# A change to a kernel

A Trainium2 kernel in raw Bass. Each change is traced through the code before it is run; then its result is given, and at the end why.

## The inputs

From the reference program:

~~~python
D_MODEL = 1024
BATCH = 1
SEQ = 1024
DEPTH = 2
DEC_BATCH = 8
DEC_SEQ = 8
PAST_LEN = 8192
PAGE_SIZE = 128
N_HEADS = 4
DQK = D_MODEL // (2 * N_HEADS)
DV = D_MODEL // N_HEADS
QK_WIDTH = N_HEADS * DQK
V_WIDTH = N_HEADS * DV
GATE_RANK = 16
GATE_TAU = 16.0
D_FF = -(-8 * D_MODEL // (3 * 256)) * 256
CHUNK = 64
EPS = 1e-6
FORGET_BIAS = 3.0
N_MLSTM = (DEPTH + 1) // 2
N_GLA = DEPTH // 2
MLSTM_IN = 2 * QK_WIDTH + 2 * V_WIDTH + 2 * N_HEADS
GLA_IN = 2 * QK_WIDTH + 2 * V_WIDTH + GATE_RANK
SPLIT_MAIN = [QK_WIDTH, 2 * QK_WIDTH, 2 * QK_WIDTH + V_WIDTH, 2 * QK_WIDTH + 2 * V_WIDTH]
kernel_name = "hybrid_mlstm_gla_decoder_step"
_drawn_inputs = setup_inputs
def setup_inputs(seed: int = 0) -> dict:
    key = jax.random.key(seed)
    ks = jax.random.split(key, 24)
    f32 = jnp.float32
    nrm = lambda k, shape, s: jax.random.normal(k, shape, f32) * s
    gain = lambda k, shape: 1.0 + nrm(k, shape, 0.05)
    return {
        "x_prompt": nrm(ks[0], (BATCH, SEQ, D_MODEL), 1.0),
        "x_sample": nrm(ks[1], (DEC_BATCH, DEC_SEQ, D_MODEL), 1.0),
        "state_mlstm_C": nrm(ks[2], (N_MLSTM, DEC_BATCH, N_HEADS, DQK, DV), 0.1),
        "state_mlstm_n": nrm(ks[3], (N_MLSTM, DEC_BATCH, N_HEADS, DQK), 0.5),
        "state_mlstm_m": nrm(ks[4], (N_MLSTM, DEC_BATCH, N_HEADS), 1.0),
        "state_gla_S": nrm(ks[5], (N_GLA, DEC_BATCH, N_HEADS, DQK, DV), 0.1),
        "g_pre_mix": gain(ks[6], (DEPTH, D_MODEL)),
        "g_post_mix": gain(ks[7], (DEPTH, D_MODEL)),
        "g_pre_ffn": gain(ks[8], (DEPTH, D_MODEL)),
        "g_post_ffn": gain(ks[9], (DEPTH, D_MODEL)),
        "w_in_mlstm": nrm(ks[10], (N_MLSTM, D_MODEL, MLSTM_IN), D_MODEL ** -0.5),
        "b_i_mlstm": nrm(ks[11], (N_MLSTM, N_HEADS), 0.1),
        "b_f_mlstm": FORGET_BIAS + nrm(ks[12], (N_MLSTM, N_HEADS), 0.5),
        "g_head_mlstm": gain(ks[13], (N_MLSTM, V_WIDTH)),
        "w_out_mlstm": nrm(ks[14], (N_MLSTM, V_WIDTH, D_MODEL), V_WIDTH ** -0.5),
        "w_in_gla": nrm(ks[15], (N_GLA, D_MODEL, GLA_IN), D_MODEL ** -0.5),
        "w_gate2_gla": nrm(ks[16], (N_GLA, GATE_RANK, QK_WIDTH), GATE_RANK ** -0.5),
        "b_gate_gla": nrm(ks[17], (N_GLA, QK_WIDTH), 0.1),
        "g_head_gla": gain(ks[18], (N_GLA, V_WIDTH)),
        "w_out_gla": nrm(ks[19], (N_GLA, V_WIDTH, D_MODEL), V_WIDTH ** -0.5),
        "w_ffn_gate": nrm(ks[20], (DEPTH, D_MODEL, D_FF), D_MODEL ** -0.5),
        "w_ffn_up": nrm(ks[21], (DEPTH, D_MODEL, D_FF), D_MODEL ** -0.5),
        "w_ffn_down": nrm(ks[22], (DEPTH, D_FF, D_MODEL), D_FF ** -0.5),
    }
def setup_inputs(seed=0):
    import zlib
    import numpy as np
    out = dict(_drawn_inputs(seed))
    spreads = {}
    factors = {}
    for name, (base, spread) in spreads.items():
        noise = np.random.default_rng([zlib.crc32(name.encode()), seed]).standard_normal(out[name].shape)
        drawn = base * np.exp(spread * noise) if base else spread * noise
        out[name] = __import__('jax').numpy.asarray(drawn.astype(out[name].dtype))
    for name, factor in factors.items():
        out[name] = (out[name] * factor).astype(out[name].dtype)
    return out
~~~

## The kernel

This version passes the check below. Parts that the changes do not touch are left out, as marked.

~~~python
from contextlib import ExitStack
import numpy as np
import concourse.bass as bass
from concourse import mybir
F32 = mybir.dt.float32
F32R = mybir.dt.float32r
U32 = mybir.dt.uint32
ALU = mybir.AluOpType
ACT = mybir.ActivationFunctionType
P = 128
D = 1024
KD = D // P
# ... lines 13 to 16 left out
L = 128
NC = SEQ // L
H = 4
DV = 256
# ... lines 21 to 45 left out
    def __init__(self, kind, layer, blk, i, j=0):
        self.kind, self.layer, self.blk, self.i, self.j = kind, layer, blk, i, j
# ... lines 48 to 67 left out
class Plan:
    def __init__(self):
        self.units = []
        self.at = {}
# ... lines 72 to 95 left out
        self.at[u.kind, u.layer, u.blk, u.i, u.j] = len(self.units)
# ... lines 97 to 109 left out
    def ffn(self, layer, blk):
        U = lambda kind, i, j=0: Unit(kind, layer, blk, i, j)
        out = [U("G", 0), U("U", 0), U("G", 1), U("U", 1)]
        for b in range(PAIRS - 1):
            if layer == 1 and blk == 1 and b < PAIRS - 2:
                gate = Seven("G")
                up = Seven("U", gate)
# ... lines 117 to 130 left out
        at, n = 0, 0
# ... lines 132 to 198 left out
    def tag(self, unit, *tag):
        self.units[unit].tags.append(tag)
def schedule(plan):
    at, units = plan.at, plan.units
# ... lines 203 to 330 left out
def mlstm(plan, blk, slots):
    tag = plan.tag
    chunks = [c for c in CHUNKS[blk] if c < NC]
    tag(slots[0][0] - (2 - blk), "mload", chunks[0])
    for c, (a, b, d, e) in zip(chunks, slots):
# ... lines 336 to 341 stand in the diff
    if blk:
        tag(e, "ma", NC)
# ... lines 344 to 346 left out
def gla(plan, blk, first, slots):
    tag = plan.tag
    tag(first, "lload", CHUNKS[blk][0])
    for c, u in zip(CHUNKS[blk], slots):
# ... lines 351 to 356 left out
        tag(u + 1, "l1" if c < NC else "l2", c)
        if c < NC:
            tag(u + 2, "l2", c)
            tag(u + 3, "lb", c)
            tag(u + 4, "le", c)
            if c + 1 in CHUNKS[blk]:
                tag(u + 5, "lvt", c + 1)
    if blk:
        return samples(plan, 1, u + 2, "le")
    return u + 5
def samples(plan, layer, u, last):
    tag = plan.tag
    tag(u - layer, "sp", layer, 0)
    at, ends = ((0, 1, 1, 2, 3, 3, 4, 4), (2, 5)) if layer else ((1, 2, 5, 6, 7, 8, 11, 12), (6, 12))
    for j in range(NB):
        tag(u + at[j], "ss", layer, j)
        if j % 4 == 3:
            tag(u + ends[j // 4], "sh", layer, j // 4)
# ... lines 375 to 412 left out
def wait(eng, sem, value):
    if value > 0:
        eng.wait_ge(sem, value)
# ... lines 416 to 419 left out
def memory(nc, ctx):
    g = Program()
    g.ps = ctx.enter_context(nc.psum_tensor("ps", [P, 8, 512], F32))
# ... lines 423 to 425 left out
    base = nc.sbuf_base - REGION
# ... lines 427 to 429 left out
    t_base = nc.sbuf_base
    g.HH[0] = sb("HH0", [P, KD, NT[0]], F32R)
    g.HL[0] = sb("HL0", [P, KD, NT[0]], F32R)
    t_end = nc.sbuf_base
    sb("t_end", [P, 4 * GW[1]])
    g.TH3 = nc.alloc_sbuf_tensor_at("t3_hi", [P, 4, GW[1]], F32R, offset=t_end)
    t_size = 4 * 4 * GW[1] * 4
    g.TH = nc.alloc_sbuf_tensor_at("t_hi", [P, 4, 4, GW[1]], F32R, offset=t_base)
    g.TL = nc.alloc_sbuf_tensor_at("t_lo", [P, 4, 4, GW[1]], F32R, offset=t_base + t_size)
    g.S2H = sb("s2_hi", [P, 512], F32R)
    g.S2L = sb("s2_lo", [P, 512], F32R)
    g.S1H = sb("s1_hi", [P, 512], F32R)
# ... lines 442 to 447 stand in the diff
    g.wlo = sb("w_lo", [P, NW, 1024], F32R)
    g.hh = sb("hid_hi", [P, 2, NT[1]], F32R)
    g.hl = sb("hid_lo", [P, 2, NT[1]], F32R)
    g.E = sb("evicted", [P, 3, NT[1]])
    g.UP = sb("proj_sums", [P, 2, GW[1]])
    g.C = sb("state", [P, H, DV + 1])
    g.ident = sb("ident", [P, P])
    g.ones = sb("ones", [P, P])
    g.avg = sb("avg", [P, P])
    g.avgr = sb("avg_r", [P, P], F32R)
# ... lines 458 to 476 left out
    at = {"n": 0, "m": 0, "l": 0}
    def piece(tag, name, shape, offset=None, dt=F32):
        size = -(-int(np.prod(shape[1:])) * 4 // 32) * 32
        if offset is None:
            offset = at[tag]
            at[tag] += size
        assert offset + size <= REGION, (tag, name, offset + size)
        return nc.alloc_sbuf_tensor_at(f"{tag}_{name}", shape, dt, offset=base + offset)
    n = g.n = Program()
    n.xs = piece("n", "xs", [P, KD, NT[1]])
    g.XR = nc.alloc_sbuf_tensor_at("xs_r", [P, KD, NT[1]], F32R, offset=base)
    g.TP = [nc.alloc_sbuf_tensor_at(f"t{i}_hi", [P, 4, GW[1]], F32R, offset=base + at["n"] + i * 16 * GW[1]) for i in range(3)]
    n.R = piece("n", "rstd", [P, NT[1]])
    n.acc = piece("n", "sum", [P, NT[1]])
    parts = at["n"]
    n.sq = piece("n", "sq", [P, 2, NT[1]])
    n.parts = piece("n", "sum_parts", [P, 2, NT[1]], parts, F32R)
    n.t = piece("n", "normed", [P, 2, NT[1]])
    g.SF = piece("n", "s2_s4", [P, 512])
    g.S4H = piece("n", "s4_hi", [P, 512], dt=F32R)
# ... lines 497 to 506 stand in the diff
    m.KB = piece("m", "k_batch", [TS, 4, P])
    m.CS = piece("m", "sample_state", [P, CRING, 2, DV + 1], at["m"])
    at["m"] += 4 * 2 * (DV + 1) * 4
    m.QK = piece("m", "qk", [P, 2 * H, L])
    vt = at["m"]
    m.VT = piece("m", "vt", [P, 8, L])
    m.AS = piece("m", "sample_scores", [TS, H, P], vt + 64)
    x = g.x = Program()
    x.QK = piece("l", "qkb", [P, 3 * H, L])
# ... lines 516 to 525 stand in the diff
    levels = at["l"]
    x.XL = piece("l", "levels", [P, NLV, H, L])
    x.CS = piece("l", "sample_state", [P, CRING, 2, DV], levels)
    x.QB = piece("l", "q_batch", [P, 4, P], levels + 12288)
    x.KB = piece("l", "k_batch", [TS, 4, P], 0)
    x.AS = piece("l", "sample_scores", [TS, H, P], 2048)
# ... lines 532 to 536 left out
SEMS = (
# ... lines 538 to 543 left out
    "qk_landed", "vt_landed", "u_landed", "wi_landed", "o_landed", "zeroed", "values_landed", "column_turned", "column_copied", "s_ready", "k_turned", "v_turned",
    "masked", "decays", "q_ready", "k_ready", "scores", "k_copied", "v_copied", "num", "kv", "small", "sq_ready",
    "ln_ready", "est", "yn", "state_added", "y_turned", "y_gated", "y_hi", "y_lo",
# ... lines 547 to 553 stand in the diff
    units, norms = plan.units, plan.norms
    s = {name: nc.alloc_semaphore(name) for name in SEMS}
    for name, n in RINGS:
        s[name] = [nc.alloc_semaphore(f"{name}{j}") for j in range(n)]
    every = [x for v in s.values() for x in (v if isinstance(v, list) else [v])]
    ps = g.ps
    M0 = 4
# ... lines 561 to 586 left out
    def TURNS(layer, c):
        return 5 * layer + c - 3
# ... lines 589 to 593 left out
    def gate_part(u, n, low):
# ... lines 595 to 612 left out
    before = None
# ... lines 614 to 632 left out
    def unit(kind, layer, blk, i, j=0):
# ... lines 634 to 690 left out
    with nc.Block() as block:
        @block.sync
        def _(sp):
            def load(n):
                u = units[n]
                wait(sp, s["w_lo"], n - NW + 1)
                if n - NW in sevens:
                    sp.wait_ge(s["sums"], 4 * (sevens[n - NW].g + 1))
                cols = 512 if u.narrow else 1024
                sp.dma_start(g.wst[:, n % NW, 0:cols], weight(u)[:, 0:cols]).then_inc(s["w_landed"][n % NW], 16)
            def xload(n):
# ... lines 702 to 705 left out
                if n == 8:
                    sp.wait_ge(s["t_lo"], 8)
# ... lines 708 to 780 left out
            def m_qkv(c):
# ... lines 782 to 789 left out
                wait(sp, s["v_turned"], TURNS(0, c) - 1)
                sp.dma_start(g.m.VT[:, :, 0:n], g.PT[8:16, :, span(c)].rearrange("m p t -> p m t")
                             ).then_inc(s["vt_landed"], 16)
            def values(layer, c):
                V = (g.x if layer else g.m).V
                wait(sp, s["kv"], NC * layer + c)
                sp.dma_start(V[:, :, 0:DV], g.VD[layer, c].rearrange("t (h v) -> t h v", h=H)
                             ).then_inc(s["values_landed"], 16)
            def m_rows(c):
                n = SIZE(c)
                wait(sp, s["num"], c)
                sp.dma_start(g.m.A[:, :, 0:n], g.UW[0, :, span(c)].partition_broadcast(P)).then_inc(s["u_landed"], 16)
                sp.dma_start(g.m.QW[:, :, 0:n], g.UW[1, :, span(c)].partition_broadcast(P)).then_inc(s["wi_landed"], 16)
# ... lines 803 to 849 left out
            def lload(c):
                blk = BLOCK(c)
                region_free(1, blk)
                if blk:
                    sp.wait_ge(s["prod"], 5 * len(GROUPS))
# ... lines 855 to 858 left out
            def l_o(c):
                if c in (0, 4):
                    landed(1, BLOCK(c), 24)
                if c >= 4:
                    sp.wait_ge(s["v_turned"], TURNS(1, c))
                o_load(c, 1)
            def lb(c):
# ... lines 866 to 875 left out
            def state_out(layer):
                sp.wait_ge(s["state_added"], NC * (layer + 1))
                dst = a["S_prompt" if layer else "C_prompt"].rearrange("l b h d v -> (l b d) h v")
                sp.dma_start(dst, g.C[:, :, 0:DV]).then_inc(s["outs"], 16)
# ... lines 880 to 895 left out
            def le(c):
                if c == NC:
                    state_out(1)
            def l2(c):
                if c == NC:
                    l_o(c)
            def ss(layer, j):
                if j == 0 and layer:
                    sp.wait_ge(s["level_done"], 8 * NC + 4)
                elif j == 0:
                    sp.wait_ge(s["s_ready"], NC + 1)
                    sp.wait_ge(s["k_turned"], NC + 1)
                    sp.wait_ge(s["v_turned"], TURNS(0, NC))
# ... lines 909 to 918 left out
            def sh(layer, half):
# ... lines 920 to 958 left out
        def _(pe):
# ... lines 960 to 1091 left out
            def seven_first(z):
# ... lines 1093 to 1097 left out
                half_product(g.whi[:, a, 0:512], g.wlo[:, a, 0:512], quarter(HH, 0, 0), quarter(HL, 0, 0), X).then_inc(s["prod"], 1)
                pe.wait_ge(s["s_lo"], 3 * z.g + 1)
                if z.first_of:
                    pe.wait_ge(s["t_lo"], z.first_of)
                vacant(z.vacated[1])
                half_product(g.S2H, g.S2L, t_high(z, 2), t_low(z, 2), Y).then_inc(s["prod"], 1)
                pe.wait_ge(s["s_lo"], 3 * z.g + 2)
                vacant(z.vacated[2])
                half_product(g.S1H, g.S1L, t_high(z, 0), t_low(z, 0), Z).then_inc(s["prod"], 1)
                pe.wait_ge(s["w_lo"], z.n + 2)
                pe.wait_ge(s["left_dve"], z.u2)
                half_product(g.whi[:, b, 0:512], g.wlo[:, b, 0:512], t_high(z, 1), t_low(z, 1), Y, False
                             ).then_inc(s["prod"], 1)
            def seven_second(z):
# ... lines 1112 to 1120 left out
                pe.wait_ge(s["s_lo"], 3 * z.g + 3)
                pe.wait_ge(s["left_dve"], z.c22)
                half_product(g.S4H, g.S4L, quarter(HH, 1, 1), quarter(HL, 1, 1), Z, False).then_inc(s["prod"], 1)
# ... lines 1124 to 1182 left out
            def column():
                pe.wait_ge(s["rstd_steps"], 5)
                for c in range(4):
                    mm = pe.matmul(ps[:, M0 + 3, c:c + 1], g.Y[0][0:1, 6, c * L:(c + 1) * L], g.ones[0:1, 0:1],
                                   start=True, stop=True)
                mm.then_inc(s["column_turned"], 1)
            def mgates(blk, j):
# ... lines 1190 to 1203 left out
                pe.matmul(ps[:, M0 + 3, c0 * H:c1 * H], g.ones[0:H, :], g.DD[:, c0:c1, :].rearrange("p c h -> p (c h)"),
# ... lines 1205 to 1222 left out
            def v_turns(c, layer, VT):
                n = SIZE(c)
                pe.wait_ge(s["vt_landed"], 16 * TURNS(layer, c))
                wait(pe, s["y_gated"], 9 * layer + c)
# ... lines 1227 to 1250 stand in the diff
                if c < NC:
                    pe.wait_ge(s["yn"], NC * layer + c + 1)
                    pe.wait_ge(s["state_added"], NC * layer + c + 1)
# ... lines 1254 to 1310 left out
            def l1(c):
                level(c, 0)
                level(c, 1)
                pe.wait_ge(s["k_copied"], NC + 1 + c + 1)
                level(c, 2)
                level(c, 3)
            def l2(c):
                if c < 4:
                    wait(pe, s["y_gated"], 9 + c)
                else:
                    pe.wait_ge(s["v_copied"], TURNS(1, c))
                pe.wait_ge(s["k_copied"], NC + 1 + c + 1)
                for v in range(4, NLV):
                    level(c, v)
                if c < NC:
                    pe.wait_ge(s["merged"], 8 * c + 2)
# ... lines 1327 to 1345 stand in the diff
            def ss(layer, j):
                x = g.x if layer else g.m
# ... lines 1348 to 1350 left out
                if j == 0:
                    pe.wait_ge(s["spread"], layer + 1)
                    pe.wait_ge(s["q_ready"], (9 * layer + NC) + 1)
                    pe.wait_ge(s["v_copied"], TURNS(layer, NC))
                    pe.wait_ge(s["k_copied"], (9 * layer + NC) + 1)
                if j == NB // 2:
                    pe.wait_ge(s["half_yn"], 2 * layer + 1)
                if j == NB - 1 and not layer:
                    for i in range(H):
                        mm = pe.matmul(ps[:, M0, 288 + i * NB:288 + (i + 1) * NB], x.KW[0:TS, i, :], g.bmr[:, 0:NB],
                                       start=True, stop=True)
                    mm.then_inc(s["keys_summed"], 1)
                if j % 2 == 0:
                    for f in range(4):
                        t = slice(32 * f, 32 * f + 32)
                        pe.matmul(out[t, :], x.AS[0:TS, h, t], x.V[0:TS, h, :], start=True, stop=False,
# ... lines 1367 to 1381 left out
                for st in (2 * j, 2 * j + 1):
                    for e in range(2):
                        t = slice(32 * e, 32 * e + 32)
                        mm = pe.matmul(ps[:, M0 + 2 + e, DV * (st % 2):DV * (st % 2 + 1)], x.KB[t, st % 4, :],
                                       x.V[t, h, 0:DV], start=True, stop=True, tile_position=BY_ROWS[e])
# ... lines 1387 to 1399 left out
        def _(act):
# ... lines 1401 to 1405 left out
            def hi(n):
# ... lines 1407 to 1410 left out
                if u.second:
                    act.wait_ge(s["sums"], 4 * u.seven.g + 1)
                if u.narrow:
                    act.activation(gate_part(u, n, 0), gate_columns(u, n), ACT.Copy).then_inc(s["w_hi"], 1)
                    return
                act.activation(g.whi[:, n % NW, :], g.wst[:, n % NW, :], ACT.Copy).then_inc(s["w_hi"], 1)
# ... lines 1417 to 1422 left out
            def s2_s1_high(z):
                act.wait_ge(s["sums"], 4 * z.g + 2)
                wait(act, s["prod"], 5 * (z.g - 1) + 2)
                act.activation(g.S2H[:, :], g.SF[:, :], ACT.Copy).then_inc(s["s_hi"], 1)
                act.wait_ge(s["sums"], 4 * z.g + 3)
                wait(act, s["prod"], 5 * (z.g - 1) + 3)
                act.activation(g.S1H[:, :], g.S1[:, :], ACT.Copy).then_inc(s["s_hi"], 1)
            def s4_high(z):
                act.wait_ge(s["sums"], 4 * z.g + 4)
                wait(act, s["prod"], 5 * z.g)
                act.activation(g.S4H[:, :], g.SF[:, :], ACT.Copy).then_inc(s["s_hi"], 1)
            def first_copy(z):
                act.wait_ge(s["prod"], 5 * z.g + 1)
# ... lines 1436 to 1442 left out
                elif z.gated0:
                    act.wait_ge(s["gated"], z.gated0 - 1)
                act.activation(U3(z), ps[:, z.banks[0], 0:GW[1]], ACT.Copy).then_inc(s["left_act"], 1)
# ... lines 1446 to 1451 left out
            def proj_silu(z, j):
# ... lines 1453 to 1455 left out
                act.activation(E, E, ACT.Silu).then_inc(s["p_silu"], 1)
# ... lines 1457 to 1462 left out
            def second_silu(z):
                act.wait_ge(s["left_dve"], z.c21)
                act.activation(g.E[:, 1, :], g.E[:, 1, :], ACT.Silu).then_inc(s["silu"], 1)
                table["now"] = "silu"
            def third_silu(z):
                act.wait_ge(s["left_dve"], z.c12)
                act.activation(g.E[:, 0, GW[1]:], g.E[:, 0, GW[1]:], ACT.Silu).then_inc(s["silu"], 1)
                table["now"] = "silu"
            def hid_high(z):
                for j, c in enumerate((1, 0)):
                    act.wait_ge(s["left_dve"], z.c11)
                    act.wait_ge(s["gated"], z.gated0 + 2 + j)
                    act.activation(g.hh[:, c, :], g.E[:, c, :], ACT.Copy).then_inc(s["hid_hi_ready"], 1)
# ... lines 1476 to 1508 left out
            def t_half(norm, i):
                act.wait_ge(s["t_sum"], 4 * (norm - 5))
# ... lines 1511 to 1513 left out
                act.activation(out, quarter(g.n.xs, *T_PLACE[i]), ACT.Copy).then_inc(s["t_hi"], 1)
            def evict(n, u):
                b = u.blk
                if u.kind == "P":
# ... lines 1518 to 1525 left out
                    if u.part is not None:
                        for grp, (slot, stored) in zip(u.groups, u.places):
# ... lines 1528 to 1530 left out
                            act.activation(g.E[:, slot, 0:NT[0]], ps[:, grp.bank, :], ACT.Copy).then_inc(s["left_act"], 1)
# ... lines 1532 to 1547 left out
                elif u.kind == "W":
# ... lines 1549 to 1560 left out
                    act.activation(grouped(g.Y[b][:, u.i, :], b), bank(grp.bank, b), ACT.Copy).then_inc(s["left_act"], 1)
# ... lines 1562 to 1574 left out
                elif u.kind == "U":
                    act.wait_ge(s["left_dve"], u.groups[0].ev)
                    act.activation(g.hh[:, u.i % 2, 0:NT[b]], g.E[:, 2, 0:NT[b]], ACT.Copy).then_inc(s["hid_hi_ready"], 1)
# ... lines 1578 to 1601 left out
            def last():
# ... lines 1603 to 1613 left out
                for k, b0 in LAST_BANK.items():
                    act.wait_ge(s["x_met"], k + 1)
                    act.activation(grouped(g.n.xs[:, k, 0:NT[1]], 1), bank(b0, 1), ACT.Copy).then_inc(s["x_summed"], 1)
            def split(n, which):
                N = norms[n]
                i = N.sum1 if which else N.sum0
                if N.part[which] == 0:
                    act.wait_ge(s["consts_first"], 32)
                    act.activation(g.avgr[:, :], g.avg[:, :], ACT.Copy).then_inc(s["avg_ready"], 1)
                act.wait_ge(s["summed"], SUM(i, 8))
                act.activation(sum_part(N.blk, 0), g.n.acc[:, 0:NT[N.blk]], ACT.Copy).then_inc(s["sum_hi"], 1)
# ... lines 1625 to 1631 left out
            def pre(n, k0, k1):
                N = norms[n]
                b = N.blk
                for k in range(k0, k1):
                    act.wait_ge(s["normed"], SUM(N.pre0 - 1, k + 1))
                    act.activation(g.HH[b][:, k, :], normed(N, k), ACT.Copy).then_inc(s["norm_hi"], 1)
# ... lines 1638 to 1669 left out
            def ma(c):
# ... lines 1671 to 1675 left out
                for h in range(H):
                    ins = act.activation(m.A[0:n, h, 0:n], m.A[0:n, h, 0:n], ACT.Exp, bias=nat(c, 0, h))
                ins.then_inc(s["decays"], 1)
                act.wait_ge(s["k_turned"], c + 1)
                wait(act, s["kv"], c)
# ... lines 1681 to 1688 stand in the diff
                    return
                act.wait_ge(s["v_turned"], TURNS(layer, c))
                wait(act, s["kv"], NC * layer + c)
                act.activation(V[0:n, :, 0:DV], ps[0:n, M0:M0 + 2, :].rearrange("p b (h v) -> p (b h) v", h=2), ACT.Copy
                               ).then_inc(s["v_copied"], 1)
# ... lines 1694 to 1709 left out
            def y_high(c, layer):
# ... lines 1711 to 1715 left out
                act.activation(g.HH[b][:, :, AT(c):AT(c) + n], TT[:, :, 0:n], ACT.Copy).then_inc(s["y_hi"], 1)
# ... lines 1717 to 1739 left out
            def la1(c):
# ... lines 1741 to 1744 left out
                wait(act, s["num"], NC + c)
# ... lines 1746 to 1752 left out
                act.activation(x.QW[:, :, 0:n], B, ACT.Exp, scale=ITAU).then_inc(s["eb"], 1)
# ... lines 1754 to 1760 left out
            def la(c):
                x, n = g.x, SIZE(c)
                v_copy(c, 1, x.V)
                act.wait_ge(s["k_turned"], NC + 1 + c + 1)
# ... lines 1765 to 1770 stand in the diff
                for h in range(H):
                    ins = act.activation(x.YN[:, h, :], ps[:, M0 + h // 2, (h % 2) * DV:(h % 2 + 1) * DV], ACT.Square,
                                         accum_out=g.SM[:, 3, h:h + 1])
                ins.then_inc(s["sq_ready"], 1)
                rms(L, 0, H, s["sq_ready"], s["ln_ready"], s["est"], NC + c + 1)
            def le(c):
                y_high(c, 1)
            def sh(layer, half):
# ... lines 1779 to 1791 left out
                ins.then_inc(s["half_sq"], 1)
                rms(P, 2 * half, 2 * half + 2, s["half_sq"], s["half_ln"], s["half_est"], i + 1)
# ... lines 1794 to 1800 stand in the diff
                act.wait_ge(s["x_landed"][k], 16)
                act.activation(g.HH[0][:, k, :], g.n.xs[:, k, 0:NT[0]], ACT.Copy,
# ... lines 1803 to 1830 left out
        def _(dve):
            def lo(n):
                dve.wait_ge(s["w_hi"], n + 1)
                u = units[n]
                if u.narrow:
                    dve.tensor_tensor(gate_part(u, n, 1), gate_columns(u, n), gate_part(u, n, 0).bitcast(F32),
                                      ALU.subtract).then_inc(s["w_lo"], 1)
                    return
                dve.tensor_tensor(g.wlo[:, n % NW, :], g.wst[:, n % NW, :], g.whi[:, n % NW, :].bitcast(F32),
                                  ALU.subtract).then_inc(s["w_lo"], 1)
# ... lines 1841 to 1851 left out
            def summed(z, j):
                dve.wait_ge(s["sums"], 4 * z.g + j)
            def s3_s2(z):
# ... lines 1855 to 1857 left out
                dve.tensor_tensor(stage(n + 1, 0), stage(n, 0), stage(n + 1, 0), ALU.subtract).then_inc(s["sums"], 1)
                summed(z, 1)
                wait(dve, s["s_lo"], 3 * z.g)
                dve.tensor_tensor(g.SF[:, :], stage(n + 1, 1), stage(n + 1, 0), ALU.subtract).then_inc(s["sums"], 1)
            def s1_sum(z):
                summed(z, 2)
                wait(dve, s["prod"], 5 * (z.g - 1) + 3)
                dve.tensor_tensor(g.S1[:, :], g.SF[:, :], stage(z.n, 0), ALU.add).then_inc(s["sums"], 1)
            def s4_sum(z):
                summed(z, 3)
                dve.wait_ge(s["s_lo"], 3 * z.g + 1)
                dve.tensor_tensor(g.SF[:, :], stage(z.n, 1), g.SF[:, :], ALU.subtract).then_inc(s["sums"], 1)
            def s_low(z, j):
                dve.wait_ge(s["s_hi"], 3 * z.g + j + 1)
                hi, lo, full = ((g.S2H, g.S2L, g.SF), (g.S1H, g.S1L, g.S1), (g.S4H, g.S4L, g.SF))[j]
                dve.tensor_tensor(lo[:, :], full[:, :], hi[:, :].bitcast(F32), ALU.subtract).then_inc(s["s_lo"], 1)
            def add_to(out, bank, u):
                return dve.tensor_tensor(out, ps[:, bank, 0:GW[1]], u, ALU.add).then_inc(s["left_dve"], 1)
            def u2_sum(z):
                dve.wait_ge(s["prod"], 5 * z.g + 2)
# ... lines 1878 to 1882 left out
                else:
                    wait(dve, s["gated"], z.gated0)
# ... lines 1885 to 1889 left out
            def u3_c22(z):
                dve.wait_ge(s["prod"], 5 * z.g + 4)
# ... lines 1892 to 1895 left out
                wait(dve, s["gated"], z.gated0)
                add_to(g.UC[:, :] if z.kind == "U" else second_tile(z)[:, GW[1]:], z.banks[2], U3(z))
            def gain(z, j):
                v = z.a if j else z.b
                dve.wait_ge(s["p_silu"], z.opened0 + 1 + j)
# ... lines 1901 to 1913 left out
            def c12(z):
                dve.wait_ge(s["prod"], 5 * z.g + 5)
# ... lines 1916 to 1920 left out
            def gate(z):
                for E, up, silu, left in ((g.E[:, 1, GW[1]:], g.UC[:, :], 1, z.c22), (g.E[:, 1, 0:GW[1]], U3(z), 1, z.c21),
                                          (g.E[:, 0, GW[1]:], U2(z), 2, z.c12)):
                    dve.wait_ge(s["silu"], z.mate.silu0 + silu)
                    dve.wait_ge(s["left_dve"], left)
                    dve.tensor_tensor(E, up, E, ALU.mult).then_inc(s["gated"], 1)
# ... lines 1927 to 2000 left out
            def t_sum(norm, i):
# ... lines 2002 to 2004 left out
                wait(dve, s["t_sum"], 4 * (norm - 6) + i)
                x = g.n.xs
                dve.tensor_tensor(quarter(x, *out), quarter(x, *a), quarter(x, *b), ALU.subtract).then_inc(s["t_sum"], 1)
            def t_half(norm, i):
                dve.wait_ge(s["t_hi"], 4 * (norm - 6) + i + 1)
                x = quarter(g.n.xs, *T_PLACE[i])
                if norm == 7:
                    dve.tensor_tensor(g.TL[:, i], x, g.TH[:, i].bitcast(F32), ALU.subtract).then_inc(s["t_lo"], 1)
                    return
                high = g.TP[i] if i < 3 else g.TH3
                dve.tensor_tensor(quarter(g.XR, *T_PLACE[i]), x, high[:, :, :].bitcast(F32), ALU.subtract
                                  ).then_inc(s["t_lo"], 1)
            def evict(n, u):
# ... lines 2018 to 2050 left out
                elif u.kind == "U":
# ... lines 2052 to 2055 left out
                    if gate.seven:
                        dve.wait_ge(s["left_act"], gate.seven.c11)
                        dve.wait_ge(s["silu"], gate.seven.silu0 + 2 - u.i % 2)
# ... lines 2059 to 2064 left out
                    dve.tensor_tensor(g.hl[:, u.i % 2, 0:NT[b]], pr, g.hh[:, u.i % 2, 0:NT[b]].bitcast(F32),
                                      ALU.subtract).then_inc(s["hid_lo_ready"], 1)
# ... lines 2067 to 2090 left out
            def split(n, which):
                N = norms[n]
                dve.wait_ge(s["sum_hi"], N.part[which] + 1)
                dve.tensor_tensor(sum_part(N.blk, 1), g.n.acc[:, 0:NT[N.blk]], sum_part(N.blk, 0).bitcast(F32),
                                  ALU.subtract).then_inc(s["sum_lo"], 1)
# ... lines 2096 to 2148 left out
            def pre(n, k0, k1):
# ... lines 2150 to 2154 left out
                def low(k):
                    dve.wait_ge(s["norm_hi"], SUM(N.pre0, k + 1))
                    dve.tensor_tensor(g.HL[b][:, k, :], normed(N, k), g.HH[b][:, k, :].bitcast(F32),
                                      ALU.subtract).then_inc(s["norm_lo"], 1)
# ... lines 2159 to 2169 left out
            def mgates(blk, j):
# ... lines 2171 to 2215 left out
                elif j == 2:
# ... lines 2217 to 2220 left out
                    step(dve.tensor_tensor(U, T1, M, ALU.subtract))
                    step(dve.tensor_tensor(I, I, T1, ALU.subtract))
# ... lines 2223 to 2244 left out
                    if blk:
                        ins = dve.tensor_copy(g.NAT[0:TS, NC:NC + 1, 0:H], nat[0:TS, NC:NC + 1, 0:H])
                    ins.then_inc(s["nat_copied"], 1)
# ... lines 2248 to 2253 stand in the diff
                mask = g.mask if c < NC else g.mask8
                dve.wait_ge(s["u_landed"], 16 * (c + 1))
                dve.tensor_tensor(A, A, mask[:, :].unsqueeze(1).to_broadcast([n, H, n]), ALU.add).then_inc(s["masked"], 1)
                dve.wait_ge(s["wi_landed"], 16 * (c + 1))
                dve.wait_ge(s["qk_landed"], 16 * (c + 1))
                dve.tensor_tensor(m.QW[:, :, 0:n], m.QK[:, 0:H, 0:n], m.QW[:, :, 0:n], ALU.mult).then_inc(s["q_ready"], 1)
# ... lines 2260 to 2265 stand in the diff
                dve.wait_ge(sem, base + 1)
                dve.scalar_tensor_tensor(SM(1), SM(0), -1.0, SM(0), ALU.mult, ALU.max).then_inc(sem, 1)
                dve.wait_ge(sem, base + 2)
# ... lines 2269 to 2271 left out
            def mb(c):
                m = g.m
                dve.wait_ge(s["num"], c + 1)
# ... lines 2275 to 2291 left out
            def md(c):
                dve.wait_ge(s["kv"], c + 1)
                for h in range(H):
                    if c == 0:
                        ins = dve.tensor_copy(g.C[:, h, :], ps[:, M0 + h, 0:DV + 1])
                        continue
                    ins = dve.scalar_tensor_tensor(g.C[:, h, :], g.C[:, h, :], g.DEC[:, c, h:h + 1],
                                                   ps[:, M0 + h, 0:DV + 1], ALU.mult, ALU.add)
                ins.then_inc(s["state_added"], 1)
            def y_gate(c, layer):
# ... lines 2302 to 2314 left out
                dve.tensor_tensor(g.HL[b][:, :, AT(c):AT(c) + n], TT, g.HH[b][:, :, AT(c):AT(c) + n].bitcast(F32),
                                  ALU.subtract).then_inc(s["y_lo"], 1)
            def me(c):
                y_gate(c, 0)
            def lgate(blk, h):
# ... lines 2320 to 2327 left out
                dve.tensor_tensor(Y[:, 2, :], Y[:, 2, :], Y[:, 1, :], ALU.subtract).then_inc(s["b_summed"], 1)
# ... lines 2329 to 2338 left out
            def level_args(c, v0, v1):
                x, n = g.x, SIZE(c)
                B = x.QK[:, 2 * H:3 * H, 0:n]
                for v in range(v0, v1):
# ... lines 2343 to 2348 left out
                    dve.tensor_tensor(halves(X, w, 1), halves(B, w, 1), mid, ALU.subtract).then_inc(s["args"], 1)
# ... lines 2350 to 2360 left out
            def la1(c):
# ... lines 2362 to 2364 left out
                if c in (0, 4, NC):
                    wait(dve, s["num"], NC + c)
                    dve.memset(x.A[:, :, :], 0.0).then_inc(s["cleared"], 1)
# ... lines 2368 to 2378 left out
            def la2(c):
# ... lines 2380 to 2385 left out
                dve.tensor_tensor(x.QW[:, :, 0:n], x.QW[:, :, 0:n], q, ALU.mult).then_inc(s["q_ready"], 1)
# ... lines 2387 to 2390 left out
            def merge(c, v0, v1):
                x, n = g.x, SIZE(c)
                A = x.A[0:n, :, 0:n]
                for v in range(v0, v1):
# ... lines 2395 to 2399 left out
                    wait(dve, s["num"], NC + c)
                    wait(dve, s["merged"], i + v)
                    b, at = LEVEL_BANK[v]
                    if v < NLV:
# ... lines 2404 to 2406 left out
                        dve.copy_predicated(halves(A, w, 1), mask.unsqueeze(1).to_broadcast(shape),
                                            ps[0:n, M0 + b, at:at + H * m].rearrange("p (h b t) -> p h b t", h=H, t=w)
                                            ).then_inc(s["merged"], 1)
                    else:
                        mask = g.lmask[0:n, NLV * L // 2:NLV * L // 2 + n]
                        dve.copy_predicated(A, mask.unsqueeze(1).to_broadcast([n, H, n]),
                                            ps[0:n, M0 + b, 0:H * n].rearrange("p (h t) -> p h t", h=H)
                                            ).then_inc(s["merged"], 1)
# ... lines 2415 to 2423 stand in the diff
                for h in range(H):
                    if c == 0:
                        ins = dve.tensor_copy(g.C[:, h, 0:DV], ps[:, M0 + 2 + h // 2, (h % 2) * DV:(h % 2 + 1) * DV])
                        continue
                    ins = dve.scalar_tensor_tensor(g.C[:, h, 0:DV], g.C[:, h, 0:DV], g.EBL[:, c % 2, h:h + 1],
# ... lines 2429 to 2445 left out
            def le(c):
# ... lines 2447 to 2449 left out
            def prepare(layer, j):
                x = g.x if layer else g.m
                if j == 0:
                    wait(dve, s["q_ready"], 9 * layer + NC + 1)
                    wait(dve, s["k_copied"], 9 * layer + NC + 1)
                    wait(dve, s["v_turned"], TURNS(layer, NC))
                    wait(dve, s["merged"] if layer else s["scores"], 8 * NC + 4 if layer else NC + 1)
# ... lines 2457 to 2459 left out
                    dve.tensor_copy(x.AS[:, :, :].rearrange("p h (f u) -> p h f u", f=4)[:, :, :, 0:16],
                                    x.A[0:TS, :, 0:TS].rearrange("p h (f u) -> p h f u", f=4)).then_inc(s["spread"], 1)
                for st in (2 * j, 2 * j + 1):
# ... lines 2463 to 2470 left out
                    dve.tensor_copy(x.QB[:, st % 4, :].rearrange("p (e u) -> p e u", e=2)[:, :, at:at + DS],
                                    batches(x.QW[:, h, 0:TS], r)).then_inc(s["qb"], 1)
# ... lines 2473 to 2476 left out
            def ss(layer, j):
                x = g.x if layer else g.m
                if j + 1 < NB:
                    prepare(layer, j + 1)
# ... lines 2481 to 2491 left out
            def sh(layer, half):
# ... lines 2493 to 2497 left out
                else:
# ... lines 2499 to 2503 left out
                    if half:
                        dve.wait_ge(s["state_added"], NC)
                        dve.tensor_copy(g.NS[:, NB * H:].unsqueeze(2), g.C[:, :, DV:DV + 1]).then_inc(s["n_saved"], 1)
# ... lines 2507 to 2514 left out
                                            None, ALU.mult)
                ins.then_inc(s["half_yn"], 1)
# ... lines 2517 to 2523 stand in the diff
            for k in range(KD):
                dve.wait_ge(s["x_landed"][k], 16)
                dve.wait_ge(s["norm_hi"], k + 1)
                j = norms[0].pre + k
                dve.scalar_tensor_tensor(g.HL[0][:, k, :], g.n.xs[:, k, 0:NT[0]], g.vec[:, j:j + 1],
                                         g.HH[0][:, k, :].bitcast(F32), ALU.mult, ALU.subtract).then_inc(s["norm_lo"], 1)
# ... lines 2530 to 2581 left out
    after = np.where(s <= l, 0.0, NEG).astype(f)
# ... lines 2583 to 2605 left out
        for at, part in copies(gates):
# ... lines 2607 to 2655 left out
~~~

## The check

Each version is built for the chip and then run in the instruction-level simulator with its race detector on. The run must end, and the outputs must be finite and agree with the reference within bounds. A version can fail by a data race, a semaphore race, a deadlock, NaN or inf, wrong values, a read of memory that it has not written, or a refusal by the build. The simulator fills memory that was never written with NaN and refuses most reads of bytes that still belong to an earlier tile. The race detector takes semaphore waits and drains, with what follows from them, as order. Queue order serves between TensorE's matmuls and transposes, except in the row-tile case below; on another engine it does not order a compute instruction's write after an earlier compute instruction's read, whatever the distance. It also counts as data races, when nothing orders them, two engines on one PSUM bank and 32-partition quadrant, reads included; two matmuls from different row tiles of one tiling mode into one bank and quadrant; and two Pool instructions in which different Q7 cores both read or both write the same 16 partitions, the cores being counted from each operand's start partition. A wait on an engine's compute instruction covers its earlier compute instructions. Most reads of SBUF or PSUM bytes last written under another tensor's name are refused, padding included.

## Change 1, to the kernel above

~~~diff
--- before.py
+++ after.py
@@ -336,6 +336,7 @@
         tag(a, "ma", c)
         if blk:
             tag(a + blk, "mv", c)
+        tag(a + 1, "mp", c)
         tag(b, "mb", c)
         tag(d, "md", c)
         tag(e, "me", c)
@@ -442,6 +443,9 @@
     s1 = nc.sbuf_base
     g.S1 = sb("s1", [P, 512])
     g.S1L = nc.alloc_sbuf_tensor_at("s1_lo", [P, 512], F32R, offset=s1)
+    g.VH = nc.alloc_sbuf_tensor_at("v_hi", [P, H, DV + 2], F32R, offset=s1 - 3 * 2048)
+    g.KH = nc.alloc_sbuf_tensor_at("k_hi", [P, H, P], F32R, offset=t_end)
+    g.AH = nc.alloc_sbuf_tensor_at("scores_hi", [P, H, L], F32R, offset=t_end + 2048)
     g.Y = [sb(f"Y{b}", [P, KD, NT[b]]) for b in range(2)]
     g.wst = sb("w_stage", [P, NW, 1024])
     g.whi = sb("w_hi", [P, NW, 1024], F32R)
@@ -497,10 +501,16 @@
     g.S4L = piece("n", "s4_lo", [P, 512], dt=F32R)
     g.UC = piece("n", "up_corner", [P, GW[1]])
     m = g.m = Program()
+    v = at["m"]
     m.V = piece("m", "v_one", [P, H, DV + 1])
+    m.VL = piece("m", "v_lo", [P, H, DV + 1], v, F32R)
+    k = at["m"]
     m.KW = piece("m", "k_weighted", [P, H, P])
+    m.KL = piece("m", "k_lo", [P, H, P], k, F32R)
     m.QW = piece("m", "q_weighted", [P, H, L])
+    scores = at["m"]
     m.A = piece("m", "scores", [P, H, L])
+    m.AL = piece("m", "scores_lo", [P, H, L], scores, F32R)
     m.YN = piece("m", "y_normed", [P, H, DV])
     m.TT = piece("m", "y_gated", [P, KD, L])
     m.QB = piece("m", "q_batch", [P, 4, P])
@@ -516,10 +526,16 @@
     vt = at["l"]
     x.VT = piece("l", "vt", [P, 8, L])
     x.TT = piece("l", "y_gated", [P, KD, L], vt)
+    v = at["l"]
     x.V = piece("l", "v", [P, H, DV])
+    x.VL = piece("l", "v_lo", [P, H, DV], v, F32R)
+    k = at["l"]
     x.KW = piece("l", "k", [P, H, P])
+    x.KL = piece("l", "k_lo", [P, H, P], k, F32R)
     x.QW = piece("l", "q_decayed", [P, H, L])
+    scores = at["l"]
     x.A = piece("l", "scores", [P, H, L])
+    x.AL = piece("l", "scores_lo", [P, H, L], scores, F32R)
     yn = at["l"]
     x.YN = piece("l", "y_normed", [P, H, DV])
     x.KD = piece("l", "k_decayed", [P, H, L], yn)
@@ -547,7 +563,7 @@
     "args", "level_exp", "level_ready", "level_done", "merged", "eb", "kd_arg", "kd_exp", "kd_ready", "cleared",
     "n_ready", "spread", "qb_zeroed", "qb", "kb", "b_inter", "b_state", "b_added", "n_saved", "keys_summed", "half_yn", "half_sq", "half_ln", "half_est",
     "half_small", "outs", "y_stored",
-    "sums", "s_hi", "s_lo", "t_sum", "t_hi", "t_lo", "prod", "silu", "gated", "p_silu",
+    "sums", "s_hi", "s_lo", "t_sum", "t_hi", "t_lo", "prod", "silu", "gated", "p_silu", "kva_hi", "kva_lo",
 )
 RINGS = (("w_landed", NW), ("x_landed", KD), ("stored", 3), ("c_landed", CRING), ("c_stored", CRING))
 def program(nc, g, plan, a):
@@ -1227,24 +1243,24 @@
                 for j in range(8):
                     mm = pe.transpose(ps[0:n, M0 + j // 4, (j % 4) * P:(j % 4 + 1) * P], VT[:, j, 0:n], g.ident[:, :])
                 mm.then_inc(s["v_turned"], 1)
+            def three(out, high, low, vh, vl, stop=True):
+                pe.matmul(out, low, vh, start=True, stop=False)
+                pe.matmul(out[:, 0:DV], high, vl, start=False, stop=False)
+                return pe.matmul(out, high, vh, start=False, stop=stop)
             def mb(c):
                 pe.wait_ge(s["zeroed"], 1 + BLOCK(c))
-                pe.wait_ge(s["k_copied"], c + 1)
-                if c < 4:
-                    pe.wait_ge(s["values_landed"], 16 * (c + 1))
-                else:
-                    pe.wait_ge(s["v_copied"], TURNS(0, c))
                 pe.wait_ge(s["q_ready"], c + 1)
-                pe.wait_ge(s["scores"], c + 1)
+                pe.wait_ge(s["kva_lo"], 3 * c + 3)
                 for h in range(H):
+                    mm = three(ps[:, M0 + h, 0:DV + 2], g.AH[:, h, :], g.m.AL[:, h, :], g.VH[:, h, :], g.m.VL[:, h, 0:DV],
+                               c == 0)
                     if c:
-                        pe.matmul(ps[:, M0 + h, 0:DV + 1], g.m.QW[:, h, :], g.C[:, h, :], start=True, stop=False)
-                    mm = pe.matmul(ps[:, M0 + h, 0:DV + 1], g.m.A[:, h, :], g.m.V[:, h, :], start=c == 0, stop=True)
+                        mm = pe.matmul(ps[:, M0 + h, 0:DV + 1], g.m.QW[:, h, :], g.C[:, h, :], start=False, stop=True)
                 mm.then_inc(s["num"], 1)
             def md(c):
                 pe.wait_ge(s["yn"], c + 1)
                 for h in range(H):
-                    mm = pe.matmul(ps[:, M0 + h, 0:DV + 1], g.m.KW[:, h, :], g.m.V[:, h, :], start=True, stop=True)
+                    mm = three(ps[:, M0 + h, 0:DV + 2], g.KH[:, h, :], g.m.KL[:, h, :], g.VH[:, h, :], g.m.VL[:, h, 0:DV])
                 mm.then_inc(s["kv"], 1)
             def y_turns(c, layer):
                 YN = (g.x if layer else g.m).YN
@@ -1327,19 +1343,17 @@
                 level(c, NLV)
             def lb(c):
                 x = g.x
-                if c < 4:
-                    pe.wait_ge(s["values_landed"], 16 * (4 + c + 1))
-                pe.wait_ge(s["merged"], 8 * c + 8)
                 pe.wait_ge(s["q_ready"], NC + 1 + c + 1)
+                pe.wait_ge(s["kva_lo"], 3 * (NC + c) + 3)
                 for h in range(H):
                     out = ps[:, M0 + h // 2, (h % 2) * DV:(h % 2 + 1) * DV]
+                    mm = three(out, g.AH[:, h, :], x.AL[:, h, :], g.VH[:, h, 0:DV], x.VL[:, h, :], c == 0)
                     if c:
-                        pe.matmul(out, x.QW[:, h, :], g.C[:, h, 0:DV], start=True, stop=False)
-                    mm = pe.matmul(out, x.A[:, h, :], x.V[:, h, :], start=c == 0, stop=True)
+                        mm = pe.matmul(out, x.QW[:, h, :], g.C[:, h, 0:DV], start=False, stop=True)
                 mm.then_inc(s["num"], 1)
                 for h in range(H):
-                    mm = pe.matmul(ps[:, M0 + 2 + h // 2, (h % 2) * DV:(h % 2 + 1) * DV], x.KW[:, h, :], x.V[:, h, :],
-                                   start=True, stop=True)
+                    mm = three(ps[:, M0 + 2 + h // 2, (h % 2) * DV:(h % 2 + 1) * DV], g.KH[:, h, :], x.KL[:, h, :],
+                               g.VH[:, h, 0:DV], x.VL[:, h, :])
                 mm.then_inc(s["kv"], 1)
             def le(c):
                 y_turns(c, 1)
@@ -1681,8 +1695,38 @@
                 for h in range(H):
                     ins = act.activation(m.KW[0:n, h, :], heads(2)[0:n, h, :], ACT.Copy, scale=nat(c, 2, h))
                 ins.then_inc(s["k_copied"], 1)
+                if c < NC:
+                    k_high(c, 0)
+            def k_high(c, layer):
+                act.wait_ge(s["k_copied"], (NC + 1) * layer + c + 1)
+                wait(act, s["kv"], NC * layer + c)
+                act.activation(g.KH[:, :, :], (g.x if layer else g.m).KW[:, :, :], ACT.Copy).then_inc(s["kva_hi"], 1)
+            def v_high(c, layer):
+                if c < 4:
+                    act.wait_ge(s["values_landed"], 16 * (4 * layer + c + 1))
+                else:
+                    act.wait_ge(s["v_copied"], TURNS(layer, c))
+                wait(act, s["kv"], NC * layer + c)
+                act.activation(g.VH[:, :, 0:DV], (g.x if layer else g.m).V[:, :, 0:DV], ACT.Copy).then_inc(s["kva_hi"], 1)
+            def a_high(c, layer):
+                if layer:
+                    act.wait_ge(s["merged"], 8 * c + 8)
+                else:
+                    act.wait_ge(s["scores"], c + 1)
+                wait(act, s["num"], NC * layer + c)
+                act.activation(g.AH[:, :, :], (g.x if layer else g.m).A[:, :, :], ACT.Copy).then_inc(s["kva_hi"], 1)
+            def mp(c):
+                if c < 4:
+                    v_high(c, 0)
+                a_high(c, 0)
+            def l1(c):
+                if c < NC:
+                    k_high(c, 1)
+                    v_high(c, 1)
             def mv(c):
                 v_copy(c, 0, g.m.V)
+                if c < NC:
+                    v_high(c, 0)
             def v_copy(c, layer, V):
                 n = SIZE(c)
                 if c < 4:
@@ -1765,6 +1809,7 @@
                 act.activation(x.KW[0:n, :, :], heads(2)[0:n], ACT.Copy).then_inc(s["k_copied"], 1)
             def lb(c):
                 x = g.x
+                a_high(c, 1)
                 exps()
                 act.wait_ge(s["num"], NC + c + 1)
                 wait(act, s["y_turned"], NC + 1 + c)
@@ -1794,7 +1839,7 @@
             steps = {"last": last, "sumx": sumx, "split": split, "rstd": rstd, "post": post, "pre": pre, "tq": t_half,
                      "mg1": mgates, "mg3": mgates, "mg4": mgates,
                      "ma": ma, "mv": mv, "mb": mb, "me": me, "lg": lgate, "la0": la0, "la1": la1, "la2": la2, "la": la,
-                     "lb": lb, "le": le, "sh": sh}
+                     "lb": lb, "le": le, "sh": sh, "mp": mp, "l1": l1}
             hi(0)
             act.wait_ge(s["vec_landed"], 16)
             for k in range(KD):
@@ -2248,6 +2293,8 @@
             def ma(c):
                 n = SIZE(c)
                 m = g.m
+                if c == 0:
+                    dve.tensor_copy(g.VH[:, :, DV:DV + 2], g.ones[:, 0:2 * H].rearrange("p (h o) -> p h o", o=2))
                 if c in (0, 4):
                     dve.memset(m.V[:, :, DV:DV + 1], 1.0).then_inc(s["zeroed"], 1)
                 A = m.A[0:n, :, 0:n]
@@ -2260,6 +2307,22 @@
                 dve.wait_ge(s["s_ready"], c + 1)
                 dve.wait_ge(s["decays"], c + 1)
                 dve.tensor_tensor(A, heads(3, n)[0:n], A, ALU.mult).then_inc(s["scores"], 1)
+            def kv_low(c, layer):
+                x, i = g.x if layer else g.m, 3 * (NC * layer + c)
+                dve.wait_ge(s["kva_hi"], i + 1)
+                dve.tensor_tensor(x.KL[:, :, :], x.KW[:, :, :], g.KH[:, :, :].bitcast(F32), ALU.subtract
+                                  ).then_inc(s["kva_lo"], 1)
+                dve.wait_ge(s["kva_hi"], i + 2)
+                dve.tensor_tensor(x.VL[:, :, 0:DV], x.V[:, :, 0:DV], g.VH[:, :, 0:DV].bitcast(F32), ALU.subtract
+                                  ).then_inc(s["kva_lo"], 1)
+            def a_low(c, layer):
+                x = g.x if layer else g.m
+                dve.wait_ge(s["kva_hi"], 3 * (NC * layer + c) + 3)
+                dve.tensor_tensor(x.AL[:, :, :], x.A[:, :, :], g.AH[:, :, :].bitcast(F32), ALU.subtract
+                                  ).then_inc(s["kva_lo"], 1)
+            def mp(c):
+                kv_low(c, 0)
+                a_low(c, 0)
             def denominator(n, c, den, h0, h1, sem, base):
                 SM = lambda r: g.SM[0:n, r, h0:h1]
                 dve.tensor_copy(SM(0), den).then_inc(sem, 1)
@@ -2415,9 +2478,12 @@
             def l1(c):
                 merge(c, 0, 4)
             def l2(c):
+                if c < NC:
+                    kv_low(c, 1)
                 merge(c, 4, NLV + 1)
             def lb(c):
                 x = g.x
+                a_low(c, 1)
                 dve.wait_ge(s["kv"], NC + c + 1)
                 if c == 0:
                     dve.wait_ge(s["outs"], 32)
@@ -2517,7 +2583,7 @@
             steps = {"last": last, "column": column, "sumx": sumx, "split": split, "rstd": rstd, "rstd_steps": rstd, "post": post, "pre": pre, "tsum": t_sum, "tq": t_half,
                      "mg1": mgates, "mg2": mgates, "mg3": mgates,
                      "mg4": mgates, "ma": ma, "mb": mb, "md": md, "me": me, "lg": lgate, "la0": la0, "la1": la1, "la2": la2, "la3": la3,
-                     "l1": l1, "l2": l2, "lb": lb, "le": le, "sp": prepare, "ss": ss, "sh": sh}
+                     "l1": l1, "l2": l2, "lb": lb, "le": le, "sp": prepare, "ss": ss, "sh": sh, "mp": mp}
             dve.memset(g.C[:, 0:2, 0:DV], 0.0).then_inc(s["blank"], 1)
             lo(0)
             dve.wait_ge(s["vec_landed"], 16)
~~~

### Trace

1. Hunks in order.
- `mlstm`: new step `mp` at unit `a + 1`, after `mv` at `a + blk`.
- `memory`: F32R aliases `VH` [P,4,258] at `s1 - 3*2048`, `KH` at `t_end`, `AH` at `t_end + 2048`.
- `m` and `l` pieces: `VL`, `KL`, `AL` laid over `V`, `KW`, `A`.
- Semaphores `kva_hi`, `kva_lo`.
- PE `mb`, `md`, `lb`: `three()` on banks M0 to M0+3; waits on `k_copied`, `values_landed`, `v_copied`, `scores`, `merged` give way to `kva_lo`.
- ACT: `k_high`, `v_high`, `a_high`, `mp`, `l1`; `a_high` heads `lb`.
- DVE: ones copied into `VH[:, :, 256:258]` at `c == 0`; `kv_low`, `a_low`, `mp`; calls in `l2`, `lb`.

2. Bytes. `S2H`, `S2L`, `S1H` take 2048 bytes each and precede `s1`, so `VH` starts on `S2H`. A head row is 258·4 = 1032 bytes, four rows 4128: `VH` covers `S2H`, `S2L` and 32 bytes of `S1H`. The ones sit at offsets 1024, 2056, 3088 and 4120, 8 bytes each. `KH` and `AH` need 4096 bytes of `t_end`, which has 16·GW[1] and carries `TH3`; GW[1] is not printed. The `piece` calls with an offset leave `at` unchanged, so the region does not grow.

3. Counts. Layer 0, c = 0: ACT `ma` gives `kva_hi` 1 (k), `mp` gives 2 (v) and 3 (a). At c = 4: `ma` 13, `mv` 14, `mp` 15; `mv` is tagged before `mp` on the same unit. Layer 1, c = 0: `l1` gives 25 and 26, `lb` 27, equal to `3*(8+0)+3`. The last, c = 7, gives 48. DVE waits `i+1`, `i+2`, `i+3` match. Do the blocks interleave? `TURNS = 5*layer + c - 3`, `NC*layer + c` and `9*layer + c` all count layer 0's chunks before layer 1's, the order the new counts use.

4. Removed waits. PE waits `kva_lo >= 3c+3`, raised by `a_low` after `kva_hi` 3c+3, raised by `a_high` after ACT's waits on `k_copied`, `values_landed` or `v_copied`, and `scores` or `merged`. A wait on an engine's compute instruction covers its earlier compute instructions, so all five removed waits are carried by the chain.

5. In-place low parts. `KL` overwrites `KW` after `kva_hi` i+1 says ACT has read it; likewise `VL` and `AL`. The next chunk's write of `KW` follows `wait(act, s["kv"], c)`, of `A` follows `wait(sp, s["num"], c)`, of `V` follows `kv`; each comes after PE's last read of the low part. Writes of `KH`, `VH` wait `kv` c and `AH` waits `num` c, which follow DVE's reads by way of `kva_lo`. In layer 1 the `cleared` memset runs only at c = 0, 4, 8, while `AL` now lies over `A`: where `A` is zero the high part is zero and the low part is zero, so the values hold. Those bytes are written again only where a `copy_predicated` reaches them, and `a_high` at c = 1 reads all of `x.A` after `x.AL` wrote the same bytes. A refusal by name is possible there; whether a predicated copy counts as a write of the whole operand is something the Trainium skill does not say.

6. PSUM flags. In `lb` heads 0 and 1 share bank M0: head 0's three or four matmuls are all issued before head 1's `start=True`, and the Trainium skill, "TensorE: Matmul & The Clock Gate", states that matmuls start and end in program order, so head 0's sum is finished when its bits are cleared. In `mb` the first matmul writes 258 columns and sets their bits; the 256- and 257-column ones add inside them. 258 ≤ 512. Column 256 is (low + high)·1, the denominator as before. F32R outputs from ACT and DVE have the forms `whi` and `wlo` use; `tensor_copy` into F32R is a new form, on whose legality the Trainium skill does not say anything.

7. Who writes the ones, and when? Only `if c == 0: dve.tensor_copy(g.VH[:, :, DV:DV + 2], ...)`. `v_high` writes columns 0:256. PE reads `g.VH[:, h, :]` in `mb` and `md` for c = 0 to 7. Order for c = 0: the copy precedes the memset that raises `zeroed`, and PE waits `zeroed >= 1`, so the first read is covered. Does anything write those bytes before c = 7? `s2_s1_high` writes all of `S2H` and `S1H`, `s_low` all of `S2L`. If a `Seven` group runs between chunk 0 and chunk 7 of layer 0, the ones are lost and `mb` reads bytes under `s2_hi`.

8. Where do `Seven` groups run? The printed creation is `layer == 1 and blk == 1 and b < PAIRS - 2` in `ffn`, after all mixers by step 3's order. A second kind exists: `proj_silu`, `second_tile(z)`, `z.kind == "U"` with an else branch, and `t_half` for two norms. Norm 7 writes `TH`, `TL`; norm 6 writes `TP` and `TH3`. `t_sum` waits `4*(norm-6)+i`, so only norms 6 and 7 do this. With two pre-norms per layer and block, eight in all, 7 is layer 1's block-1 FFN and 6 is a layer-1 norm ahead of it. The `S` buffers and `TH3` are therefore idle through layer 0, and the ones survive to c = 7. Layer 1 reads `VH[:, h, 0:DV]` only.

9. Layer 1 against the `Seven` of norm 6. The projection groups use `t_high(z, ·)`, which for norm 6 includes `TH3`, under `KH` and `AH`, and `S2H`, `S2L`, `S1H`, under `VH`. `lload` has `if blk: sp.wait_ge(s["prod"], 5 * len(GROUPS))`, so block 1's chunks 4 to 7 start after the projection products. Block 0's chunks 0 to 3 have no such wait. Mixer steps are tagged onto weight units, that is, they run inside the matmul stream. Do chunks 0 to 3 of layer 1 coincide with block 1's projection? The `l` pieces share the region with the `n` pieces: `XR` and `n.xs` lie at `base`, `TP`, `SF`, `S4H`, `S4L` further on, all in use during a `Seven` group, and `x.QK`, `x.VT`, `x.V` also start at `base`. The passing layout therefore cannot run a mixer chunk while those groups are live. `schedule` and `region_free` are left out.

10. Hand-over edges. Projection's last PE read of `S2H`, `TH3` precedes `prod`; `k_high(4, 1)` waits `k_copied` 14 and `v_high` waits `v_copied`, both downstream of the loads behind `lload`'s wait. In the other direction ACT's `t_half` into `TH3` and `s2_s1_high` follow a norm of block data; for the first group `wait(act, s["prod"], -3)` is skipped, so order against PE's reads of `VH` in chunk 3 rests on `region_free`-type waits and on `sums`, partly left out. `s3_s2`'s opening lines are among them.

11. New waits and cycles. `k_high` in ACT `l1` waits `k_copied`, raised by ACT `la`, which PE `l1` already needs. `kv_low` in DVE `l2` needs ACT `l1`, one unit earlier, which needs `values_landed` for c < 4 from SP `values`, gated by `kv` of the chunk before. Where SP issues `values` is left out; PE formerly needed it only at `lb`, two units later. `a_high` in `lb` needs `merged` 8c+8 from DVE `l2`, an earlier unit.

12. Weighing. Counts, removed waits, flags and the ones column close on printed lines. No fault is certain. Possible ones, in order met: a build refusal on the F32R copy, a name refusal on `x.A` at c = 1 of layer 1, a race at the hand-over of the `S` buffers. The riskiest new access is `VH` over `S2H` and `S2L`, closed for block 1 by `sp.wait_ge(s["prod"], 5 * len(GROUPS))` and for the ones by `zeroed`. The forecast is a pass, with moderate confidence.

Verdict before the run: it passes the check (chance of passing: 57 in 100).

### Result

The version read memory that it had not written, or went out of bounds.

~~~text
RuntimeError: Attempt to read data for sbuf tensor l_scores_93 (id: 93) accessed memory that's potentially conflicting with
  - l_scores_lo_94 (line 488, 
~~~

## Trying a fix

Step 5 found this: the message's `l_scores_93` is `x.A`, and `l_scores_lo_94` is `x.AL`; the text is cut after `line 488`. One repair puts the low scores outside `x.A`, whose zeros must survive. The second half of `x.YN` avoids `x.KD` and adds no region bytes.

~~~diff
--- before.py
+++ after.py
@@ -534,9 +534,8 @@
     x.KL = piece("l", "k_lo", [P, H, P], k, F32R)
     x.QW = piece("l", "q_decayed", [P, H, L])
-    scores = at["l"]
     x.A = piece("l", "scores", [P, H, L])
-    x.AL = piece("l", "scores_lo", [P, H, L], scores, F32R)
     yn = at["l"]
     x.YN = piece("l", "y_normed", [P, H, DV])
+    x.AL = piece("l", "scores_lo", [P, H, L], yn + 2048, F32R)
     x.KD = piece("l", "k_decayed", [P, H, L], yn)
     levels = at["l"]
~~~

`x.AL` now fills the last 2048 of `x.YN`'s 4096 bytes, so `x.A` keeps its name and zeros between memsets. ACT's Square rewrites `x.YN` only after `num`, hence after PE read `x.AL`. The next `a_low` likely follows `y_turned` through DVE's `y_gate`, left out. Region size is unchanged. Hidden risks are that edge and the hand-over of `VH` and `KH` to `S2H` and `TH3`; a pass is more likely than not. Chance of passing: 73 in 100.

The patched version passed the check.

The run confirms that separating `x.AL` from `x.A` removes the refusal; the patched version was not run on a chip. It moves the low scores to other bytes and keeps all three products. The zeros in `x.A` likely held by value before the patch too, as step 5 found, so the patch likely only quiets the check: what was lost was the name. The `y_turned` edge was a guess at left-out lines.

## Why change 1 failed

The rule is the check's: most reads of SBUF or PSUM bytes last written under another tensor's name are refused. In the passing kernel only `x.A`'s own name wrote those bytes in a mixer block, so the memsets at c = 0, 4 and 8 served the chunks despite the masked merges.

Likely only the checker objects: bytes no merge writes hold 0 in both parts, provided the same positions are merged each chunk (the masks are partly left out; not run on a chip).

The trace in hindsight. Step 5 reached the place: "`a_high` at c = 1 reads all of `x.A` after `x.AL` wrote the same bytes. A refusal by name is possible there". It then left the matter on whether a predicated copy counts as a whole write, looking to the Trainium skill although the refusal rule is the check's. It did not test the printed operands: the level merges write `halves(A, w, 1)`, and the one copy that names all of `A` is masked. A pass needed that masked copy to rename every byte with no earlier read, and no printed line gives that.

Step 12 said "No fault is certain" and named `VH` the riskiest access, leaving this fault among the possible ones on an open question. The F32R `tensor_copy` it listed first built; the patched version keeps it and the `VH`, `KH`, `AH` aliases, which settles nothing about the chip. The counts of steps 2 and 3 recount correctly. Step 9 is wrong that `x.VT` and `x.V` start at `base`: of the three it names, `x.QK` does, and the other two follow it in the region, which does not touch this fault.

To carry over. When a change lays a new alias over a buffer and writes it in place, check that, before each later read under the original name (most such reads are checked), that name has really rewritten every byte of the alias's write that the read covers. A buffer cleared only on some trips and refilled by predicated copies does not meet that under this check's naming rule where no copy's mask writes some of those bytes.
